# A change to a kernel

A Trainium2 kernel in raw Bass. Each change is traced through the code before it is run; then its result is given, and at the end why.

## The inputs

From the reference program:

~~~python
D_MODEL = 1024
BATCH = 1
SEQ = 256
DEPTH = 1
RET_HEADS = 8
RET_DK = 64
RET_DV = 128
RET_CHUNK = 128
ROPE_BASE = 10000.0
SB_HEADS = 8
SB_DH = 64
SB_BLOCK = 128
PEER_HEADS = 8
N_KEYS = 128
N_EXPERTS = N_KEYS * N_KEYS
PEER_TOPK = 16
PEER_DKEY = 256
PEER_CHUNK = 128
EPS = 1e-6
RET_QK = RET_HEADS * RET_DK
RET_V = RET_HEADS * RET_DV
SB_W = SB_HEADS * SB_DH
IN_SIZES = (RET_QK, RET_QK, RET_V, RET_V, SB_W, SB_W, SB_W, D_MODEL, D_MODEL)
IN_WIDTH = sum(IN_SIZES)
DEPTH_2 = 2
CHUNK = 64
N_MIXERS = 2
N_A_LAYERS = (DEPTH_2 + 1) // 2
N_B_LAYERS = DEPTH_2 // 2
SGU_CHUNK = 2 * CHUNK
SGU_HALF = D_MODEL
SGU_GROUPS = 16
SGU_GROUP_DIM = SGU_HALF // SGU_GROUPS
RWKV_HEAD_DIM = 64
RWKV_HEADS = D_MODEL // RWKV_HEAD_DIM
DECAY_LORA = 64
AAA_LORA = 64
GATE_LORA = 160
GN_EPS = 64e-5
N_SHIFT_MIX = 6
FFN_DIM = 2816
CONV_WIDTH = 3
RMS_EPS = 1e-6
_drawn_inputs = setup_inputs
def setup_inputs(seed=0):
    out = dict(first_inputs(seed))
    for name, value in second_inputs(seed + 1).items():
        if name != "x":
            out[name + "_2"] = value
    return out
def setup_inputs(seed=0):
    import zlib
    import numpy as np
    out = dict(_drawn_inputs(seed))
    spreads = {}
    factors = {'ret_k_norm': 2.995,
     'ret_group_norm': 2.78,
     'sb_q_norm': 3.978,
     'sb_k_norm': 4.257,
     'sgu_b_in_2': 3.666,
     'sgu_g_v_2': 5.213,
     'rwkv_w1_2': 8.0,
     'rwkv_w2_2': 8.0,
     'rwkv_a0_2': 3.331,
     'rwkv_a1_2': 8.0,
     'rwkv_a2_2': 8.0,
     'rwkv_k_k_2': 3.266,
     'rwkv_ln_w_2': 3.01,
     'rwkv_ln_b_2': 7.784,
     'ffn_conv_b_2': 3.216}
    for name, (base, spread) in spreads.items():
        noise = np.random.default_rng([zlib.crc32(name.encode()), seed]).standard_normal(out[name].shape)
        drawn = base * np.exp(spread * noise) if base else spread * noise
        out[name] = __import__('jax').numpy.asarray(drawn.astype(out[name].dtype))
    for name, factor in factors.items():
        out[name] = (out[name] * factor).astype(out[name].dtype)
    return out
~~~

## The kernel

This version passes the check below. Parts that the changes do not touch are left out, as marked.

~~~python
import numpy as np
import concourse.bass as bass
from concourse import mybir
P = 128
D = 1024
KT = D // P
SEQ = 256
TC = SEQ // P
HEADS = 8
DK = 64
DV = 128
N_KEYS = 128
# ... lines 13 to 16 left out
RCH = 64
NRC = SEQ // RCH
PAIRS = 8
# ... lines 20 to 30 left out
RQ, RK, RV, SQ, SK, SV, RG, GA, GB = 0, 512, 1024, 2048, 2560, 3072, 3584, 4608, 5632
# ... lines 32 to 34 left out
CONST_AT = {}
_at = 0
for _n, _w in CONST_PARTS:
    CONST_AT[_n] = (_at, _w)
# ... lines 39 to 44 left out
PARAM_AT = {}
# ... lines 46 to 50 left out
UNIT_W = 2048
RAW_SLOTS = 5
HI_SLOTS = 3
UNIT_PARTS = [("WIN", 26), ("BRET", 4), ("BSB", 2), ("WOUT", 4), ("WQ", 8), ("SV", 4), ("SU", 4), ("WS", 1), ("SOUT", 4),
              ("R", 4), ("K", 4), ("LORA1", 1), ("LORA2", 1), ("V", 4), ("GATE1", 1), ("GATE2", 1), ("WO", 4)]
UNIT_AT = {}
_at = 0
for _n, _w in UNIT_PARTS:
    UNIT_AT[_n] = _at
    _at += _w
N_UNITS = _at
WHOLE_UNITS = [UNIT_AT[_n] for _n in ("WS", "LORA1", "LORA2", "GATE1", "GATE2")]
SPLIT_UNITS = [n for n in range(N_UNITS) if n not in WHOLE_UNITS]
SLOT_OF = [n % RAW_SLOTS if n < UNIT_AT["R"] else (n - UNIT_AT["R"]) % RAW_SLOTS for n in range(N_UNITS)]
BEFORE = [max([m for m in range(n) if SLOT_OF[m] == SLOT_OF[n]], default=None) for n in range(N_UNITS)]
N_WIN = 13
ROWS_RING = 8
# ... lines 68 to 79 stand in the diff
    def __init__(self, eng, sem):
        self.eng, self.sem, self.n = eng, sem, 0
    def mark(self, ins):
        ins.then_inc(self.sem, 1)
        self.n += 1
    def sync(self):
        self.eng.wait_ge(self.sem, self.n)
# ... lines 87 to 89 left out
def build(nc, d_x, d_const, d_param, d_rows, d_ring, d_k12, d_u, d_v, d_up, d_down, d_brow, d_final, d_out, upto=99):
    plan = BankPlan()
    sems = {}
    def S(name):
        if name not in sems:
            sems[name] = nc.alloc_semaphore(name)
        return sems[name]
    base = (nc.sbuf_base + 31) // 32 * 32
    total = (nc.sbuf_base + nc.sbuf_bytes_remaining - base) // 4
    def view(name, at, shape, dt=F32):
        return nc.alloc_sbuf_tensor_at(name, [P] + list(shape), dt, offset=base + 4 * at)
    at = 0
# ... lines 102 to 115 left out
    XN_AT = at - TC * D
    XT = keep("XT", [KT, SEQ])
    XT_AT = at - KT * SEQ
    QK_GAIN_AT = at
    qk_gain = keep("qk_gain", [4, DK])
    stat = keep("stat", [512])
    EXTRA_AT = at
    at += 1536
    RING_AT = at
    SLOT_W = 2 * UNIT_W
    raw_at = [RING_AT + UNIT_W * n for n in range(RAW_SLOTS)]
    unit_raw = [view(f"unit_raw{n}", w, [UNIT_W]) for n, w in enumerate(raw_at)]
    unit_lo = [view(f"unit_lo{n}", w, [UNIT_W], F32R) for n, w in enumerate(raw_at)]
    HI_AT = RING_AT + RAW_SLOTS * UNIT_W
    unit_hi = [view(f"unit_hi{n}", HI_AT + UNIT_W * n, [UNIT_W], F32R) for n in range(HI_SLOTS)]
    ARENA_AT = RING_AT + (RAW_SLOTS + HI_SLOTS) * UNIT_W
# ... lines 132 to 135 left out
    def C(name):
        a, w = CONST_AT[name]
        return const[:, a:a + w]
# ... lines 139 to 142 left out
    ident = C("ident")
    decay = C("decay").rearrange("p (h i) -> p h i", h=HEADS)
    cos, sin = (C(n).rearrange("p (c f) -> p c f", c=TC) for n in ("cos", "sin"))
# ... lines 146 to 164 left out
    Y = proj[:, :, RQ:RQ + 1024]
# ... lines 166 to 205 left out
    MASKS_AT = CONST_AT["up_to"][0]
# ... lines 207 to 243 left out
    as_f32 = lambda t: t[:, :, :].bitcast(F32)
    g_final = b_v
    def unit(name, n, shape=(KT, SEQ), dt=F32):
        return view(name, ARENA_AT + 2048 * n, list(shape), dt)
    XX = unit("XX", 0)
# ... lines 249 to 292 stand in the diff
    raw_loaded = [S(f"raw{i}_loaded") for i in range(RAW_SLOTS)]
    release = {}
    hi_made = {}
    def wait_loaded(eng, n):
        eng.wait_ge(raw_loaded[SLOT_OF[n]], 16 * (SLOT_OF[:n].count(SLOT_OF[n]) + 1))
# ... lines 298 to 308 stand in the diff
    def wait_x(eng, i, cs=range(TC)):
        for c in cs:
            if i == 0:
                eng.wait_ge(S(f"x{c}_loaded"), 16)
            elif i % 2:
                for j in range(2):
                    wait_drained(eng, ({1: "wo", 3: "so", 5: "wo2"}[i], j, c))
            else:
                eng.wait_ge(S("experts_added" if i == 2 else "ffn_added"), {2: 0, 4: 0, 6: 4}[i] + 2 * c + 2)
    def bc(ap, shape):
        return ap.to_broadcast([P] + list(shape))
    with nc.Block() as block:
# ... lines 321 to 336 stand in the diff
                return hi, lo, lambda: pe.wait_ge(S("unit_hi_ready"), h + 1), lambda: pe.wait_ge(S("unit_lo_ready"), h + 1)
            def whole_unit(n):
                wait_loaded(pe, n)
                return unit_raw[SLOT_OF[n]]
# ... lines 341 to 351 left out
            def rows(name, n, j, x_hi_, x_lo_, halves=2, arrived=None):
                outs = [fill((name, j, c)) for c in range(TC)]
                for half in range(halves):
                    hi, lo, wait_hi, wait_lo = parts(n + half, 4)
                    at_ = lambda x, k, c: x[:, 4 * half + k, c * P:(c + 1) * P]
# ... lines 357 to 395 left out
            def heads_turned(s):
                pe.wait_ge(S("qk_ready"), s + 1)
                for g in range(2):
                    o = fill(("qk", s, g))
                    for j in range(4):
                        m, c = 2 * g + j // 2, j % 2
                        at_ = (RQ, RK, SQ, SK)[s] + m * P
# ... lines 403 to 432 left out
            def stick_values(half):
# ... lines 434 to 436 left out
                for h in range(4):
                    r = slice(DK * (h % 2), DK * (h % 2) + DK)
                    at_ = (h // 2) * SEQ
# ... lines 440 to 684 left out
            for x, (name, after) in enumerate((("w2", "lw"), ("a2", "la"))):
                wait_drained(pe, (after,))
                for b in range(4):
                    o = fill((name, b))
                    for m in range(2):
                        at_ = 1024 * x + (2 * b + m) * P
# ... lines 691 to 711 left out
            wait_drained(pe, ("lg",))
            for b in range(4):
                o = fill(("g2", b))
                for m in range(2):
                    at_ = (2 * b + m) * P
                    mm(o[:, m * SEQ:(m + 1) * SEQ], g2[:, at_:at_ + P], lora[:, 2, :], start=True, stop=False)
# ... lines 718 to 848 stand in the diff
                for c in range(NRC):
                    t = nc.tensor.transpose(o[0:DK, c * P:(c + 1) * P], ys[:, c, p, :], ident)
                full(("yt", p), t)
            def yg_arrived(k):
# ... lines 853 to 860 left out
        def _(sp):
            def load(n, free=False):
                if BEFORE[n] is not None and not free:
                    wait_released(sp, BEFORE[n])
                sp.dma_start(unit_raw[SLOT_OF[n]][:, :], d_ring[n]).then_inc(raw_loaded[SLOT_OF[n]], 16)
# ... lines 866 to 874 left out
            last = {1: UNIT_AT["BRET"], 2: UNIT_AT["WQ"]}.get(upto, UNIT_AT["SV"])
# ... lines 876 to 945 left out
            if upto >= 7:
# ... lines 947 to 958 left out
                for c in range(NRC):
                    for par in range(2):
                        src = vtok[RCH * (c % 2):RCH * (c % 2) + RCH, c // 2, :].rearrange("p (m q v) -> p m q v", m=PAIRS, q=2)[:, :, par, :]
# ... lines 962 to 979 left out
        def _(act):
# ... lines 981 to 1019 left out
            def copy(name, dst):
                o = wait_filled(act, name)
                drain(name, A(dst, o[:, :], ACT.Copy))
# ... lines 1023 to 1165 left out
            def feed_forward(l):
                base_ = FBLOCKS * l
                at_ = PARAM_AT[f"conv{l}"]
# ... lines 1169 to 1260 left out
            A(ssT[:, :, :], ssT[:, :, :], ACT.Sqrt).then_inc(S("kk_sd"), 1)
# ... lines 1262 to 1265 left out
            A(sgT[:, :, :], sgT[:, :, :], ACT.Exp, scale=DECAY_SCALE).then_inc(S("exp_ready"), 1)
# ... lines 1267 to 1273 left out
            t.then_inc(S("bonus_scaled"), 1)
            o = wait_filled(act, ("lg",))
            A(lora[:, 2, :], o[:, 0:SEQ], ACT.Sigmoid)
            act.wait_ge(S("lora_zeroed"), 1)
# ... lines 1278 to 1296 stand in the diff
            copy(("y_", NRC - 1), ys[:, NRC - 1, :, :])
            act.wait_ge(S("ys_ms"), 2)
            A(stat[:, last_scale:160], stat[:, last_scale:160], ACT.Sqrt).then_inc(S("ys_sd"), 1)
            units_ahead(UNIT_AT["WO"] + 1)
# ... lines 1301 to 1310 left out
        def _(ve):
            V = nc.vector
            step = Steps(ve, S("dve_steps"))
            V.memset(warm[:, :], 1.0).then_inc(S("warm_ready"), 1)
            def norm_rows(i):
                wait_x(ve, i)
                ve.wait_ge(S("norm_ss"), 2 * i + 2)
                V.tensor_scalar(stat[:, 16 + 2 * i:18 + 2 * i], stat[:, 2 * i:2 * i + 2], 1.0 / D, EPS, ALU.mult, ALU.add).then_inc(S("norm_ms"), 1)
# ... lines 1319 to 1332 left out
            def lo_of(name, dst, hi, gain=None):
                o = wait_filled(ve, name)
                ve.wait_ge(S("turned_hi"), hi_made[name])
                for m in range(2):
                    src = o[:, m * SEQ:(m + 1) * SEQ]
# ... lines 1338 to 1343 left out
            def norm_split(i, gain, x_lo_):
                for b in range(4):
                    two = slice(2 * b, 2 * b + 2)
                    lo_of(("xt", i, b), x_lo_[:, two, :], x_hi[:, two, :], (gain, 2 * b))
            def copy(name, dst):
                o = wait_filled(ve, name)
                drain(name, V.tensor_copy(dst, o[:, :]))
# ... lines 1351 to 1361 left out
            def heads_view(s):
                at_ = (RQ, RK, SQ, SK)[s]
                return proj[:, :, at_:at_ + 512].rearrange("p c (h d) -> p c h d", h=HEADS)
            def head_norm(s):
# ... lines 1366 to 1384 left out
                x1, x2 = x[:, :, :, 0:half], x[:, :, :, half:DK]
# ... lines 1386 to 1424 left out
                V.tensor_copy(stat[:, 480:481], C("ones")[:, 0:1]).then_inc(S("stick_log_ready"), 1)
# ... lines 1426 to 1547 left out
            step.mark(V.tensor_copy(iota_bank[:, 0:N_KEYS], C("iota")))
            step(V.tensor_copy(ones_bank[:, :], bc(C("ones")[:, 0:1], [512])))
# ... lines 1550 to 1636 left out
            def feed_forward(l):
                base_ = FBLOCKS * l
                at_ = PARAM_AT[f"conv{l}"]
# ... lines 1640 to 1704 left out
            V.tensor_tensor_scan(flat(clT), starts[:, :], flat(sgT), 0.0, ALU.mult, ALU.add).then_inc(S("cl_ready"), 1)
            ve.wait_ge(S("cl_ready"), 1)
            V.tensor_tensor(sgT[:, :, :], clT[:, :, :], sgT[:, :, :], ALU.subtract).then_inc(S("cl_before_ready"), 1)
            for b in range(4):
                o = wait_filled(ve, ("kn", b))
                drain(("kn", b), V.tensor_scalar(ssT[:, 2 * b:2 * b + 2, :], o[:, :].rearrange("p (m t) -> p m t", m=2), 1e-24, None, ALU.max))
            ve.wait_ge(S("rate_ready"), 1)
            V.tensor_tensor(kfT[:, :, :], kT[:, :, :], rateT[:, :, :], ALU.mult).then_inc(S("kf_ready"), 1)
            ve.wait_ge(S("kk_sd"), 1)
            step(V.reciprocal(ssT[:, :, :], ssT[:, :, :]))
            V.tensor_tensor(kkT[:, :, :], kkT[:, :, :], ssT[:, :, :], ALU.mult).then_inc(S("kk_ready"), 1)
# ... lines 1716 to 1719 left out
            step.mark(V.scalar_tensor_tensor(kkT[:, :, :], kkT[:, :, :], -1.0, sgT[:, :, :], ALU.mult, ALU.mult))
            step.mark(V.tensor_copy(dec_end, decT[:, :, :].rearrange("p m (c t) -> p m c t", t=RCH)[:, :, :, RCH - 1]))
            ve.wait_ge(S("bonus_ready"), 1)
            step.mark(V.tensor_tensor(rT[:, :, :], rT[:, :, :], decT[:, :, :], ALU.mult))
# ... lines 1724 to 1746 stand in the diff
                step(V.tensor_reduce(each(64, c), ys[:, c, :, :], AX, ALU.add))
                V.tensor_scalar(each(64, c), each(64, c), 1.0 / DK, None, ALU.mult).then_inc(S("rows_mean_ready"), 1)
# ... lines 1749 to 1805 stand in the diff
            ve.wait_ge(S("ln_loaded"), 32)
            scale = stat[:, 96:128].rearrange("p (c m) -> p c m", c=NRC)
            def rows_variance(cs):
                w = slice(PAIRS * cs.start, PAIRS * cs.stop)
                V.tensor_scalar(stat[:, 128:160][:, w], stat[:, 96:128][:, w], 1.0 / DK, GN_EPS, ALU.mult, ALU.add).then_inc(S("ys_ms"), 1)
            def rows_scaled(cs, turn):
# ... lines 1812 to 1814 left out
                ve.wait_ge(S("rows_shift_ready"), cs.stop)
                for h in range(2):
                    m = slice(h * PAIRS // 2, (h + 1) * PAIRS // 2)
                    step(V.tensor_tensor(ys[:, cs, m, :], ys[:, cs, m, :], bc(scale[:, cs, m].unsqueeze(3), [cs.stop - cs.start, PAIRS // 2, DK]), ALU.mult))
                    V.tensor_tensor(ys[:, cs, m, :], ys[:, cs, m, :], vst[:, cs, m, :], ALU.add).then_inc(S("ys_ready"), 1)
            step.sync()
            early, late = slice(0, NRC - 1), slice(NRC - 1, NRC)
# ... lines 1822 to 1825 left out
            ve.wait_ge(S("rows_mean_ready"), NRC)
# ... lines 1827 to 1837 left out
            for p in range(PAIRS):
                o = wait_filled(ve, ("yt", p))
                src = o[0:DK, :].rearrange("v (c q t) -> v c q t", c=NRC, q=2)
# ... lines 1841 to 1855 left out
        def _(g):
# ... lines 1857 to 1901 left out
                    lo_up(i * 2 + 2, 0)
                    lo_down(i * 2 + 1, 1)
                lo_down(FBLOCKS - 1, 0)
            feed_forward(0)
# ... lines 1906 to 1911 stand in the diff
            units_lo(UNIT_AT["WO"])
            g.wait_ge(S("kf_ready"), 1)
# ... lines 1914 to 1930 stand in the diff
                y = ys[:, c, :, :]
                g.wait_ge(S("rows_mean_ready"), c + 1)
                mean = stat[:, 64 + PAIRS * c:64 + PAIRS * (c + 1)]
                step(TT(y, y, bc(mean.unsqueeze(2), [PAIRS, DK]), ALU.subtract))
                TT(ysq[:, c, :, :], y, y, ALU.mult).then_inc(S("rows_squared"), 1)
                g.wait_ge(S("rows_squared"), c + 1)
                step(TT(y, y, ln_w[:, :, :], ALU.mult))
            def rows_shift(c):
                wait_filled(g, ("y_", c))
                wait_drained(g, ("bo", c))
# ... lines 1941 to 1967 stand in the diff
            units_lo(N_UNITS)
            if upto >= 8:
                feed_forward(1)
def _constants():
    out = np.zeros((P, CONST_W), np.float32)
    def put(name, a):
        at, w = CONST_AT[name]
# ... lines 1975 to 1999 left out
def _layout(inputs):
    f = {k: np.asarray(v) for k, v in inputs.items()}
    z = np.float32
    def tiles(w, width=512):
# ... lines 2004 to 2006 left out
    rq, rk, rv, rg, sq, sk, sv, ga, gb = np.split(w_in, np.cumsum([512, 512, 1024, 1024, 512, 512, 512, 1024])[:8], axis=1)
# ... lines 2008 to 2011 left out
    for unit, n, at in ((lora1, "rwkv_w1_2", 0), (lora1, "rwkv_a1_2", 512), (gate1, "rwkv_g1_2", 0)):
# ... lines 2013 to 2064 left out
~~~

## The check

Each version is built for the chip and then run in the instruction-level simulator with its race detector on. The run must end, and the outputs must be finite and agree with the reference within bounds. A version can fail by a data race, a semaphore race, a deadlock, NaN or inf, wrong values, a read of memory that it has not written, or a refusal by the build. The simulator fills memory that was never written with NaN and refuses most reads of bytes that still belong to an earlier tile.

## Change 1, to the kernel above

~~~diff
--- before.py
+++ after.py
@@ -68,12 +68,14 @@
 class BankPlan:
     def __init__(self):
         self.uses = [0] * 8
+        self.fills = [0] * 8
         self.at = {}
         self.next = 0
-    def take(self, name):
+    def take(self, name, fills=1):
         b = self.next
         self.next = (b + 1) % 8
-        self.at[name] = (b, self.uses[b])
+        self.fills[b] += fills
+        self.at[name] = (b, self.uses[b], self.fills[b])
         self.uses[b] += 1
         return self.at[name]
 class Steps:
@@ -249,44 +251,53 @@
     MX = [unit("MX0", 1), unit("MX1", 2)]
     mx_lo = [unit("mx_lo0", 1, dt=F32R), unit("mx_lo1", 2, dt=F32R)]
     mx_hi = [unit("mx_hi0", 7, dt=F32R), unit("mx_hi1", 9, dt=F32R)]
-    rT, kT, sgT, aaT, gT = (unit(n, 3 + i) for i, n in enumerate(("rT", "kT", "sgT", "aaT", "gT")))
+    r_k_a = unit("r_k_a", 3, (3, KT, SEQ))
+    rT, kT, kkT = (r_k_a[:, i, :, :] for i in range(3))
+    sgT, aaT, gT = unit("sgT", 9), unit("aaT", 6), unit("gT", 7)
     vst = unit("vst", 8, (NRC, PAIRS, DK))
     bonusT = unit("bonusT", 0)
     vtok = XN
-    kkT, ssT, kfT, rateT = unit("kkT", 9), unit("ssT", 8), kT, bonusT
+    ssT, kfT, rateT = unit("ssT", 8), kT, bonusT
     clT = view("clT", DECAY_AT, [KT, SEQ])
     starts = view("starts", BROW_AT, [KT * SEQ])
     decT = clT
     incT = view("incT", XT_AT, [KT, SEQ])
     one_less_ka = stat[:, 360:360 + KT]
     lora = view("lora", EXTRA_AT, [4, SEQ])
-    spare_at = [raw_at[SLOT_OF[UNIT_AT["WO"] + i // 2]] + 1024 * (i % 2) for i in range(8)]
-    def twice(name, at_, i):
-        return [view(f"{name}{n}", w, [PAIRS, P]) for n, w in enumerate((at_, spare_at[i]))]
-    bd_a, bd_r = twice("bd_a", ARENA_AT + 2048 * 1, 0), twice("bd_r", ARENA_AT + 2048 * 1 + 1024, 1)
-    bd_b, bd_k, bd_n = (view(n, ARENA_AT + w, [PAIRS, P]) for n, w in (("bd_b", 2048 * 2), ("bd_k", 2048 * 2 + 1024), ("bd_n", 2048 * 5)))
-    BD = [bd_a[0], bd_r[0], bd_b, bd_k, bd_n, bd_a[1], bd_r[1]]
-    kslot = [HI_AT + 1024 * i for i in range(6)] + [raw_at[(SLOT_OF[UNIT_AT["WO"]] + 4) % RAW_SLOTS] + 1024 * i for i in range(2)]
-    m_xd, m_yd, m_ex, m_x2, m_y2, m_x4, m_y4 = (
-        view(n, kslot[i], [PAIRS, P]) for i, n in enumerate(("m_xd", "m_yd", "m_ex", "m_x2", "m_y2", "m_x4", "m_y4")))
-    m_r = twice("m_r", kslot[7], 2)
-    ak, rb = twice("ak", XT_AT, 3), twice("rb", XT_AT + 1024, 4)
-    rk_, btok = twice("rk_", XN_AT, 5), twice("btok", XN_AT + 1024, 6)
-    ktok = twice("ktok", ARENA_AT + 2048 * 5 + 1024, 7)
-    st8 = view("st8", EXTRA_AT, [PAIRS, DK])
-    rhs8 = view("rhs8", EXTRA_AT + 512, [PAIRS, DK])
-    u8 = view("u8", EXTRA_AT + 1024, [PAIRS, DK])
+    by_head = lambda name, at_, n=1: view(name, at_, [PAIRS, DK] if n == 1 else [PAIRS, n, DK])
+    chunk_at = [RING_AT + 3584 * c for c in range(NRC)]
+    rb_x = [by_head(f"rb_x{c}", w, 2) for c, w in enumerate(chunk_at)]
+    rk_ak = [by_head(f"rk_ak{c}", w + 1024, 2) for c, w in enumerate(chunk_at)]
+    m_inv, btok, ktok = ([by_head(f"{n}{c}", w + 2048 + 512 * i) for c, w in enumerate(chunk_at)] for i, n in enumerate(("m_inv", "btok", "ktok")))
+    SPARE_AT = RING_AT + 3584 * NRC
+    assert SPARE_AT + 1024 + 512 <= ARENA_AT
+    lane_at = [[ARENA_AT + 2048 + 512 * i for i in range(6)], [XN_AT + 512 * i for i in range(6)],
+               [ARENA_AT + 2048 * 9 + 512 * i for i in range(4)] + [SPARE_AT, SPARE_AT + 512]]
+    m_ex, m_y, m_x2, m_y2, m_x4, m_y4 = ([by_head(f"{n}{e}", w[i]) for e, w in enumerate(lane_at)] for i, n in enumerate(("m_ex", "m_y", "m_x2", "m_y2", "m_x4", "m_y4")))
+    st = [by_head("st0", EXTRA_AT), by_head("st1", SPARE_AT + 1024)]
+    rhs8 = by_head("rhs8", EXTRA_AT + 512)
+    u8 = by_head("u8", EXTRA_AT + 1024)
+    COMPACT_AT = CONST_AT["cos"][0]
+    iu_su, iu_su16 = (view(n, COMPACT_AT + P * i, [2, DK]) for i, n in enumerate(("iu_su", "iu_su16")))
+    eu_c, sl16_c = (view(n, COMPACT_AT + 2 * P + DK * i, [DK]) for i, n in enumerate(("eu_c", "sl16_c")))
+    assert COMPACT_AT + 3 * P <= MASKS_AT
+    ident_c = view("ident_c", CONST_AT["iota"][0], [DK])
+    compact = [(iu_su[:, 0, :], "iu"), (iu_su[:, 1, :], "su"), (iu_su16[:, 0, :], "iu"), (iu_su16[:, 1, :], "su16"),
+               (eu_c[:, :], "eu"), (sl16_c[:, :], "sl16"), (ident_c[:, :], "ident")]
     ys = const[:, DECAY_AT:DECAY_AT + 2048].rearrange("p (c m v) -> p c m v", c=NRC, m=PAIRS)
     ygT = unit("ygT", 0)
     yg_lo, yg_hi = unit("yg_lo", 0, dt=F32R), unit("yg_hi", 2, dt=F32R)
     ysq = view("ysq", BROW_AT, [NRC, PAIRS, DK])
     dec_end = stat[:, 256:256 + 32].rearrange("p (m c) -> p m c", m=PAIRS)
     bonus = stat[:, 320:320 + 32].rearrange("p (c m) -> p c m", c=NRC)
-    def bd_sources(c):
-        return (bd_a[c % 2], kkT), (bd_r[c % 2], rT), (bd_b, aaT), (bd_k, kfT), (bd_n, bonusT)
-    def bd_block(dst, src, c, par):
-        r = slice(DK * par, DK * par + DK)
-        return dst[r, :, RCH * par:RCH * par + RCH], src[r, :, c * RCH:(c + 1) * RCH]
+    def head(par):
+        return slice(DK * par, DK * par + DK)
+    def of_chunk(t, c):
+        return lambda r, p: t[r, p, c * RCH:(c + 1) * RCH]
+    def by_pair(t):
+        return lambda r, p: t[r, p, :]
+    def part_of(t, i):
+        return lambda r, p: t[r, p, i, :]
     PS = [nc.alloc_psum_tensor(f"bank{b}", [P, 512], F32) for b in range(8)]
     filled = [S(f"bank{b}_filled") for b in range(8)]
     drained = [S(f"bank{b}_drained") for b in range(8)]
@@ -298,11 +309,11 @@
     def wait_released(eng, n):
         eng.wait_ge(*release[n])
     def wait_filled(eng, name):
-        b, k = plan.at[name]
-        eng.wait_ge(filled[b], k + 1)
+        b, _, fills = plan.at[name]
+        eng.wait_ge(filled[b], fills)
         return PS[b]
     def wait_drained(eng, name):
-        b, k = plan.at[name]
+        b, k, _ = plan.at[name]
         eng.wait_ge(drained[b], k + 1)
     def drain(name, ins):
         ins.then_inc(drained[plan.at[name][0]], 1)
@@ -321,16 +332,16 @@
         @block.tensor
         def _(pe):
             mm = nc.tensor.matmul
-            def fill(name):
-                b, k = plan.take(name)
+            def fill(name, fills=1):
+                b, k, _ = plan.take(name, fills)
                 if k:
                     pe.wait_ge(drained[b], k)
                 return PS[b]
             def full(name, ins):
                 ins.then_inc(filled[plan.at[name][0]], 1)
             def release_when_filled(n, name):
-                b, k = plan.at[name]
-                release[n] = (filled[b], k + 1)
+                b, _, fills = plan.at[name]
+                release[n] = (filled[b], fills)
             def parts(n, kt):
                 h = SPLIT_UNITS.index(n)
                 hi, lo = (w[:, :].rearrange("p (k n) -> p k n", k=kt) for w in (unit_hi[h % HI_SLOTS], unit_lo[SLOT_OF[n]]))
@@ -718,131 +729,157 @@
                     t = mm(o[:, m * SEQ:(m + 1) * SEQ], g2[:, 1024 + at_:1024 + at_ + P], lora[:, 3, :], start=False, stop=True)
                 full(("g2", b), t)
             release_when_filled(UNIT_AT["GATE2"], ("g2", 3))
-            def products_half(b, name, lhs, rhs):
-                o = fill(name + (b,))
-                for j in range(4):
-                    t = mm(o[:, j * P:(j + 1) * P], lhs[:, 4 * b + j, :], rhs[:, 4 * b + j, :], start=True, stop=True)
-                full(name + (b,), t)
-            def turned_half(b, name, src):
-                o = fill(name + (b,))
-                for j in range(4):
-                    t = nc.tensor.transpose(o[:, j * P:(j + 1) * P], src[:, 4 * b + j, :], ident)
-                full(name + (b,), t)
-            def turned_of(name, src, result, c):
+            def full_by_heads(name, last):
+                for t in last:
+                    full(name, t)
+            def add_products(o, lhs, rhs, ps=range(PAIRS), width=DK, first=True, last=True, closed=True):
+                ends = [None, None]
+                for i, p in enumerate(ps):
+                    for par in range(2):
+                        r = head(par)
+                        start = first and (closed or i == 0)
+                        ends[par] = mm(o[r, i * width:(i + 1) * width], lhs(r, p), rhs(r, p), start=start, stop=last, skip_group_check=not closed)
+                return ends
+            def products(name, lhs, rhs):
+                full_by_heads(name, add_products(fill(name, 2), lhs, rhs))
+            def wide_products(name, lhs, rhs):
                 for b in range(2):
-                    wait_drained(pe, (name, c, b))
-                    turned_half(b, (result, c), src)
-            def products(name, lhs, rhs):
+                    full_by_heads(name + (b,), add_products(fill(name + (b,), 2), lhs, rhs, range(4 * b, 4 * b + 4), 2 * DK))
+            ident_of = lambda r, p: ident[r, r]
+            r_and_a = lambda c: lambda r, p: r_k_a[r, 0:3:2, p, c * RCH:(c + 1) * RCH]
+            a_of, r_of, b_of, k_of, n_of = (lambda c, t=t: of_chunk(t, c) for t in (kkT, rT, aaT, kfT, bonusT))
+            xd_of, ak_of = (lambda c, t=t: part_of(t[c], 1) for t in (rb_x, rk_ak))
+            rb_of, rk_of = (lambda c, t=t: part_of(t[c], 0) for t in (rb_x, rk_ak))
+            inv_of, bt_of, kt_of = (lambda c, t=t: by_pair(t[c]) for t in (m_inv, btok, ktok))
+            v_of = lambda c: lambda r, p: vst[r, c, p, :]
+            def made(c, *names):
+                for n in names:
+                    wait_drained(pe, (n, c))
+            def x_and_y(c):
+                products(("y", c), a_of(c), b_of(c))
+                wide_products(("x", c), b_of(c), r_and_a(c))
+            def squares(c, e):
+                made(c, "y")
                 for b in range(2):
-                    products_half(b, name, lhs, rhs)
-            def turned(name, src):
+                    wait_drained(pe, ("x", c, b))
+                products(("x2", c), by_pair(m_y[e]), xd_of(c))
+                products(("y2", c), xd_of(c), by_pair(m_y[e]))
+            def fourths(c, e):
+                made(c, "x2", "y2")
+                products(("x4", c), by_pair(m_y2[e]), by_pair(m_x2[e]))
+                products(("y4", c), by_pair(m_x2[e]), by_pair(m_y2[e]))
+                pe.wait_ge(S("r1_ready"), c + 1)
+                products(("r2", c), by_pair(m_y2[e]), inv_of(c))
+            def eighths(c, e):
+                made(c, "x4", "y4")
+                products(("y8", c), by_pair(m_x4[e]), by_pair(m_y4[e]))
+                made(c, "r2")
+                products(("r3", c), by_pair(m_y4[e]), inv_of(c))
+            def blocks_done(c):
+                made(c, "y8", "r3")
+                products(("r4", c), xd_of(c), inv_of(c))
+            def blocks_turned(c):
+                made(c, "r4")
+                products(("q", c), inv_of(c), ident_of)
+            def across(c, e):
+                made(c, "q")
+                products(("m", c), by_pair(m_x2[e]), by_pair(m_ex[e]))
+                products(("mT", c), by_pair(m_ex[e]), by_pair(m_x2[e]))
+            def across_squared(c, e):
+                made(c, "mT")
+                products(("w", c), by_pair(m_y2[e]), inv_of(c))
+                made(c, "m")
+                products(("m2t", c), by_pair(m_y[e]), by_pair(m_y2[e]))
+            def inverse(c, e):
+                made(c, "m2t", "w")
+                products(("tt", c), by_pair(m_x4[e]), inv_of(c))
+            def k_with_both(c):
+                wide_products(("ka", c), k_of(c), r_and_a(c))
+            def by_token(c):
+                products(("bt", c), b_of(c), ident_of)
+                products(("kt", c), k_of(c), ident_of)
+            def bonus_sums(c):
+                o = fill(("bo", c), 2)
+                full_by_heads(("bo", c), add_products(o, n_of(c), lambda r, p: C("ones")[r, 0:1], width=1))
+            def step_rhs(c):
                 for b in range(2):
-                    turned_half(b, name, src)
-            def both(name):
-                for b in range(2):
-                    wait_drained(pe, name + (b,))
+                    wait_drained(pe, ("ka", c, b))
+                o = fill(("rhs", c), 2)
+                add_products(o, ak_of(c), v_of(c), closed=False, last=False)
+                if c:
+                    pe.wait_ge(S("state_ready"), c)
+                full_by_heads(("rhs", c), add_products(o, a_of(c), by_pair(st[c % 2]), closed=False, first=False))
+            def step_u(c):
+                made(c, "tt", "rhs")
+                products(("u", c), inv_of(c), by_pair(rhs8))
+            def step_add(c):
+                made(c, "kt", "bt")
+                o = fill(("ds", c), 2)
+                add_products(o, kt_of(c), v_of(c), closed=False, last=False)
+                made(c, "u")
+                full_by_heads(("ds", c), add_products(o, bt_of(c), by_pair(u8), closed=False, first=False))
+            def step_out(c):
+                o = fill(("y_", c), 2)
+                add_products(o, r_of(c), by_pair(st[c % 2]), closed=False, last=False)
+                add_products(o, rk_of(c), v_of(c), closed=False, first=False, last=False)
+                made(c, "u")
+                full_by_heads(("y_", c), add_products(o, rb_of(c), by_pair(u8), closed=False, first=False))
             pe.wait_ge(S("vst_loaded"), 16 * 8)
             pe.wait_ge(S("state_zeroed"), 1)
-            def half_of(b, c, after, outs):
-                for n in after:
-                    wait_drained(pe, (n, c, b))
-                for n, lhs, rhs in outs:
-                    products_half(b, (n, c), lhs, rhs)
-            def step_rhs(c):
-                s = c % 2
-                for n in ("ak", "rb", "rk", "bt", "kt"):
-                    both((n, c))
-                if c:
-                    pe.wait_ge(S("state_ready"), c)
-                o = fill(("rhs", c))
-                for p in range(PAIRS):
-                    w = slice(p * DK, (p + 1) * DK)
-                    mm(o[:, w], bd_a[s][:, p, :], st8[:, p, :], start=True, stop=False)
-                    t = mm(o[:, w], ak[s][:, p, :], vst[:, c, p, :], start=False, stop=True)
-                full(("rhs", c), t)
-            def step_u(c):
-                both(("tt", c))
-                wait_drained(pe, ("rhs", c))
-                o = fill(("u", c))
-                for p in range(PAIRS):
-                    w = slice(p * DK, (p + 1) * DK)
-                    t = mm(o[:, w], m_r[c % 2][:, p, :], rhs8[:, p, :], start=True, stop=True)
-                full(("u", c), t)
-            def step_add(c):
-                s = c % 2
-                wait_drained(pe, ("u", c))
-                o = fill(("ds", c))
-                for p in range(PAIRS):
-                    w = slice(p * DK, (p + 1) * DK)
-                    mm(o[:, w], btok[s][:, p, :], u8[:, p, :], start=True, stop=False)
-                    t = mm(o[:, w], ktok[s][:, p, :], vst[:, c, p, :], start=False, stop=True)
-                full(("ds", c), t)
-            out_bank = []
-            def step_out(c, half):
-                s = c % 2
-                wait_drained(pe, ("u", c))
-                if half == 0:
-                    out_bank.append(fill(("y_", c)))
-                o = out_bank[-1]
-                for p in range(half * PAIRS // 2, (half + 1) * PAIRS // 2):
-                    w = slice(p * DK, (p + 1) * DK)
-                    mm(o[:, w], bd_r[s][:, p, :], st8[:, p, :], start=True, stop=False)
-                    mm(o[:, w], rb[s][:, p, :], u8[:, p, :], start=False, stop=False)
-                    t = mm(o[:, w], rk_[s][:, p, :], vst[:, c, p, :], start=False, stop=True)
-                if half:
-                    full(("y_", c), t)
-            for c in range(NRC):
-                a_, r_, inv = bd_a[c % 2], bd_r[c % 2], m_r[c % 2]
-                pe.wait_ge(S("bd_ready"), c + 1)
-                products(("x", c), bd_b, a_)
-                products(("ak", c), bd_k, a_)
-                products(("rb", c), bd_b, r_)
-                turned_of("x", m_xd, "y", c)
-                products(("rk", c), bd_k, r_)
-                turned(("bt", c), bd_b)
-                turned(("kt", c), bd_k)
-                o = fill(("bo", c))
-                for p in range(PAIRS):
-                    t = mm(o[:, p:p + 1], bd_n[:, p, :], C("ones")[:, 0:1], start=True, stop=True)
-                full(("bo", c), t)
-                for b in range(2):
-                    half_of(b, c, ("y",), (("x2", m_yd, m_xd),))
-                if c:
-                    step_rhs(c - 1)
-                turned_of("x2", m_x2, "y2", c)
-                for b in range(2):
-                    half_of(b, c, ("y2",), (("x4", m_y2, m_x2),))
-                for b in range(2):
-                    pe.wait_ge(S("r1_ready"), 2 * c + b + 1)
-                    half_of(b, c, (), (("r2", m_y2, inv),))
-                turned_of("x4", m_x4, "y4", c)
-                if c:
-                    step_u(c - 1)
-                for b in range(2):
-                    half_of(b, c, ("y4",), (("y8", m_x4, m_y4),))
-                    half_of(b, c, ("r2",), (("r3", m_y4, inv),))
-                for b in range(2):
-                    half_of(b, c, ("y8", "r3"), (("r4", m_xd, inv),))
-                if c:
-                    step_add(c - 1)
-                turned_of("r4", inv, "q", c)
-                if c:
-                    step_out(c - 1, 0)
-                for b in range(2):
-                    half_of(b, c, ("q",), (("m", m_x2, m_ex),))
-                if c:
-                    step_out(c - 1, 1)
-                turned_of("m", m_yd, "mt", c)
-                for b in range(2):
-                    half_of(b, c, ("mt",), (("m2t", m_yd, m_y2),))
-                for b in range(2):
-                    half_of(b, c, ("m2t",), (("v1", m_x4, inv),))
-                for b in range(2):
-                    half_of(b, c, ("v1",), (("tt", m_y2, inv),))
-            step_rhs(NRC - 1)
-            step_u(NRC - 1)
-            for half in range(2):
-                step_out(NRC - 1, half)
+            pe.wait_ge(S("chunks_ready"), 1)
+            first = range(3)
+            for c in first:
+                x_and_y(c)
+            for c in first:
+                squares(c, c)
+            for c in first:
+                fourths(c, c)
+            for c in first:
+                eighths(c, c)
+            for c in first:
+                blocks_done(c)
+            k_with_both(0)
+            for c in first:
+                blocks_turned(c)
+            k_with_both(1)
+            for c in first:
+                across(c, c)
+            for c in first:
+                across_squared(c, c)
+            k_with_both(2)
+            for c in first:
+                inverse(c, c)
+            for c in first:
+                by_token(c)
+                bonus_sums(c)
+            c = NRC - 1
+            x_and_y(c)
+            step_rhs(0)
+            squares(c, 0)
+            step_u(0)
+            fourths(c, 0)
+            step_add(0)
+            eighths(c, 0)
+            step_out(0)
+            blocks_done(c)
+            step_rhs(1)
+            blocks_turned(c)
+            k_with_both(c)
+            step_u(1)
+            across(c, 0)
+            step_add(1)
+            across_squared(c, 0)
+            step_out(1)
+            step_rhs(2)
+            inverse(c, 0)
+            by_token(c)
+            step_u(2)
+            bonus_sums(c)
+            step_add(2)
+            step_out(2)
+            step_rhs(3)
+            step_u(3)
+            step_out(3)
             for p in range(PAIRS):
                 pe.wait_ge(S("ys_ready"), 2 * p // PAIRS + 3)
                 o = fill(("yt", p))
@@ -1278,19 +1315,52 @@
             drain(("lg",), A(lora[0:32, 3, :], o[0:32, SEQ:2 * SEQ], ACT.Sigmoid))
             for b in range(4):
                 copy(("g2", b), gT[:, 2 * b:2 * b + 2, :])
-            for c in range(NRC):
-                def half_copy(b, name, dst):
-                    copy((name, c, b), dst[:, 4 * b:4 * b + 4, :])
-                for name, dst in (("y", (m_yd,) * 2), ("bt", btok), ("kt", ktok)):
-                    for b in range(2):
-                        half_copy(b, name, dst[c % 2])
+            first = range(3)
+            def copies(cs, name, dst):
+                for c in cs:
+                    copy((name, c), dst(c))
+            lane = lambda c: c % 3
+            of = lambda t: lambda c: t[lane(c)][:, :, :]
+            kept = lambda t: lambda c: t[c][:, :, :]
+            def out_rows(c):
+                copy(("y_", c), ys[:, c, :, :])
+            def squares(cs):
+                for c in cs:
+                    copies([c], "x2", of(m_x2))
+                    copies([c], "y2", of(m_y2))
+            def fourths(cs):
+                for c in cs:
+                    copies([c], "x4", of(m_x4))
+                    copies([c], "y4", of(m_y4))
+            def eighths(cs):
+                copies(cs, "y8", lambda c: rb_x[c][:, :, 1, :])
+            def by_token(c):
+                copies([c], "bt", kept(btok))
+                copies([c], "kt", kept(ktok))
+            def bonus_sums(c):
                 o = wait_filled(act, ("bo", c))
                 drain(("bo", c), A(bonus[:, c, :], o[:, 0:PAIRS], ACT.Copy))
-                for name, dst in (("x2", m_x2), ("y2", m_y2), ("x4", m_x4), ("y4", m_y4), ("y8", m_xd), ("q", m_x2), ("mt", m_y2), ("m2t", m_x4)):
-                    if name == "mt" and c:
-                        copy(("y_", c - 1), ys[:, c - 1, :, :])
-                    for b in range(2):
-                        half_copy(b, name, dst)
+            squares(first)
+            fourths(first)
+            eighths(first)
+            copies(first, "q", of(m_x2))
+            copies(first, "mT", of(m_y2))
+            copies(first, "m2t", of(m_x4))
+            for c in first:
+                by_token(c)
+                bonus_sums(c)
+            last = range(NRC - 1, NRC)
+            squares(last)
+            fourths(last)
+            eighths(last)
+            out_rows(0)
+            copies(last, "q", of(m_x2))
+            copies(last, "mT", of(m_y2))
+            copies(last, "m2t", of(m_x4))
+            out_rows(1)
+            by_token(NRC - 1)
+            bonus_sums(NRC - 1)
+            out_rows(2)
             last_scale = 128 + PAIRS * (NRC - 1)
             act.wait_ge(S("ys_ms"), 1)
             A(stat[:, 128:last_scale], stat[:, 128:last_scale], ACT.Sqrt).then_inc(S("ys_sd"), 1)
@@ -1724,23 +1794,18 @@
             step.mark(V.tensor_tensor(kfT[:, :, :], kfT[:, :, :], incT[:, :, :], ALU.mult))
             step.sync()
             ve.wait_ge(S("bonus_scaled"), 1)
-            V.tensor_copy(stat[:, 481:482], C("ones")[:, 0:1]).then_inc(S("bd_free"), 1)
-            for n, (dst, src) in enumerate(bd_sources(0)):
-                ve.wait_ge(S("bd_zeroed"), n + 1)
-                for par in range(2):
-                    t = V.tensor_copy(*bd_block(dst, src, 0, par))
-            t.then_inc(S("bd_ready"), 1)
-            quad = lambda o: o[:, :].rearrange("p (j n) -> p j n", j=4)
+            V.tensor_copy(stat[:, 481:482], C("ones")[:, 0:1]).then_inc(S("chunks_ready"), 1)
             eight = lambda o: o[:, :].rearrange("p (m v) -> p m v", m=PAIRS)
+            lane = lambda c: c % 3
             def step_copy(c, name, dst):
                 o = wait_filled(ve, (name, c))
                 drain((name, c), V.tensor_copy(dst[:, :, :], eight(o)))
             def step_state(c):
-                wait_filled(ve, ("y_", c))
                 o = wait_filled(ve, ("ds", c))
-                drain(("ds", c), V.tensor_tensor(st8[:, :, :], eight(o), st8[:, :, :], ALU.add))
+                new = st[(c + 1) % 2][:, :, :]
+                drain(("ds", c), V.tensor_tensor(new, eight(o), st[c % 2][:, :, :], ALU.add))
                 wait_drained(ve, ("ds", c))
-                V.tensor_tensor(st8[:, :, :], st8[:, :, :], bc(dec_end[:, :, c:c + 1], [PAIRS, DK]), ALU.mult).then_inc(S("state_ready"), 1)
+                V.tensor_tensor(new, new, bc(dec_end[:, :, c:c + 1], [PAIRS, DK]), ALU.mult).then_inc(S("state_ready"), 1)
             each = lambda a, c: stat[:, a + PAIRS * c:a + PAIRS * (c + 1)]
             def rows_mean(c):
                 wait_drained(ve, ("y_", c))
@@ -1749,57 +1814,74 @@
             def rows_squares(c):
                 ve.wait_ge(S("rows_squared"), c + 1)
                 step.mark(V.tensor_reduce(each(96, c), ysq[:, c, :, :], AX, ALU.add))
-            for c in range(NRC):
-                inv = m_r[c % 2]
-                def masked(b, name, *dst):
+            def masked(c, name, dst, mask):
+                o = wait_filled(ve, (name, c))
+                drain((name, c), V.tensor_tensor(dst[:, :, :], eight(o), bc(mask[:, :].unsqueeze(1), [PAIRS, DK]), ALU.mult))
+            def masked_pairs(c, name, dst, masks, across=None):
+                for b in range(2):
                     o = wait_filled(ve, (name, c, b))
-                    for n, (d, mask) in enumerate(dst):
-                        t = V.tensor_tensor(d[:, 4 * b:4 * b + 4, :], quad(o), bc(C(mask).unsqueeze(1), [4, P]), ALU.mult)
-                        if n == len(dst) - 1:
-                            drain((name, c, b), t)
-                        else:
-                            step.mark(t)
-                def summed(b, name, after=None):
-                    o = wait_filled(ve, (name, c, b))
-                    if after:
-                        wait_drained(ve, (after, c, b))
-                    r = inv[:, 4 * b:4 * b + 4, :]
-                    drain((name, c, b), V.tensor_tensor(r, quad(o), r, ALU.add))
-                def half_copy(b, name, dst):
-                    o = wait_filled(ve, (name, c, b))
-                    drain((name, c, b), V.tensor_copy(dst[:, 4 * b:4 * b + 4, :], quad(o)))
-                for b in range(2):
-                    masked(b, "x", (m_xd, "su16"), (m_ex, "eu"))
-                step.sync()
-                for b in range(2):
+                    two = o[:, :].rearrange("p (j n v) -> p j n v", j=4, n=2)
                     h = slice(4 * b, 4 * b + 4)
-                    V.tensor_tensor(inv[:, h, :], m_xd[:, h, :], bc(ident.unsqueeze(1), [4, P]), ALU.add).then_inc(S("r1_ready"), 1)
-                for name, dst, mask in (("ak", ak, "su"), ("rb", rb, "iu"), ("rk", rk_, "iu")):
-                    for b in range(2):
-                        masked(b, name, (dst[c % 2], mask))
-                if c:
-                    step_copy(c - 1, "rhs", rhs8)
-                ve.wait_ge(S("r1_ready"), 2 * c + 2)
-                for b in range(2):
-                    summed(b, "r2")
-                if c:
-                    step_copy(c - 1, "u", u8)
-                for b in range(2):
-                    summed(b, "r3", "r2")
-                for b in range(2):
-                    summed(b, "r4", "r3")
-                for b in range(2):
-                    half_copy(b, "m", m_yd)
-                if c:
-                    step_state(c - 1)
-                for b in range(2):
-                    summed(b, "v1", "r4")
-                for b in range(2):
-                    summed(b, "tt", "v1")
-                if c >= 1:
-                    rows_mean(c - 1)
-                if c >= 2:
-                    rows_squares(c - 2)
+                    t = V.tensor_tensor(dst[:, h, :, :], two, bc(masks[:, :, :].unsqueeze(1), [4, 2, DK]), ALU.mult)
+                    if across is not None:
+                        step.mark(t)
+                        t = V.tensor_tensor(across[:, h, :], two[:, :, 1, :], bc(eu_c[:, :].unsqueeze(1), [4, DK]), ALU.mult)
+                    drain((name, c, b), t)
+            def x_and_y(c):
+                masked(c, "y", m_y[lane(c)], sl16_c)
+                masked_pairs(c, "x", rb_x[c], iu_su16, across=m_ex[lane(c)])
+            def k_with_both(c):
+                masked_pairs(c, "ka", rk_ak[c], iu_su)
+            def summed(c, name, after=None):
+                o = wait_filled(ve, (name, c))
+                if after:
+                    wait_drained(ve, (after, c))
+                r = m_inv[c][:, :, :]
+                drain((name, c), V.tensor_tensor(r, eight(o), r, ALU.add))
+            ve.wait_ge(S("compact_ready"), len(compact))
+            first = range(3)
+            for c in first:
+                x_and_y(c)
+            for c in first:
+                ve.wait_ge(S("r1_ready"), c + 1)
+                summed(c, "r2")
+            for c in first:
+                summed(c, "r3", "r2")
+            for c in first:
+                summed(c, "r4", "r3")
+            k_with_both(0)
+            k_with_both(1)
+            for c in first:
+                step_copy(c, "m", m_y[lane(c)])
+            for c in first:
+                summed(c, "w", "r4")
+            k_with_both(2)
+            for c in first:
+                summed(c, "tt", "w")
+            c = NRC - 1
+            x_and_y(c)
+            step_copy(0, "rhs", rhs8)
+            step_copy(0, "u", u8)
+            ve.wait_ge(S("r1_ready"), c + 1)
+            summed(c, "r2")
+            step_state(0)
+            summed(c, "r3", "r2")
+            summed(c, "r4", "r3")
+            step_copy(1, "rhs", rhs8)
+            k_with_both(c)
+            step_copy(1, "u", u8)
+            step_copy(c, "m", m_y[lane(c)])
+            step_state(1)
+            summed(c, "w", "r4")
+            step_copy(2, "rhs", rhs8)
+            summed(c, "tt", "w")
+            step_copy(2, "u", u8)
+            rows_mean(0)
+            step_state(2)
+            rows_mean(1)
+            rows_squares(0)
+            rows_mean(2)
+            rows_squares(1)
             step_copy(NRC - 1, "rhs", rhs8)
             step_copy(NRC - 1, "u", u8)
             rows_squares(NRC - 2)
@@ -1906,6 +1988,9 @@
             if upto < 7:
                 return
             nc.gpsimd.memset(lora[:, 3, :], 0.0).then_inc(S("lora_zeroed"), 1)
+            g.wait_ge(S("masks_loaded"), 16)
+            for dst, name in compact:
+                nc.gpsimd.tensor_tensor(dst, C(name)[:, 0:DK], C(name)[:, DK:P], ALU.add).then_inc(S("compact_ready"), 1)
             nc.gpsimd.memset(starts[:, :], 1.0).then_inc(S("starts_ones"), 1)
             g.wait_ge(S("starts_ones"), 1)
             nc.gpsimd.memset(starts[:, :].rearrange("p (n t) -> p n t", t=RCH)[:, :, 0:1], 0.0).then_inc(S("starts_ready"), 1)
@@ -1914,17 +1999,8 @@
             for b in range(4):
                 wait_drained(g, ("r", b))
             nc.gpsimd.tensor_tensor(bonusT[:, :, :], rT[:, :, :], kfT[:, :, :], ALU.mult).then_inc(S("bonus_ready"), 1)
-            for n, t in enumerate(BD):
-                if n == 0:
-                    for c in range(TC):
-                        wait_filled(g, ("v", 1, c))
-                elif n == 2:
-                    wait_filled(g, ("lg",))
-                elif n == 4:
-                    g.wait_ge(S("bd_free"), 1)
-                nc.gpsimd.memset(t[:, :, :], 0.0).then_inc(S("bd_zeroed"), 1)
             wait_filled(g, ("g2", 3))
-            nc.gpsimd.memset(st8[:, :, :], 0.0).then_inc(S("state_zeroed"), 1)
+            nc.gpsimd.memset(st[0][:, :, :], 0.0).then_inc(S("state_zeroed"), 1)
             step = Steps(g, S("pool_steps"))
             TT = nc.gpsimd.tensor_tensor
             def rows_centred(c):
@@ -1941,27 +2017,14 @@
                 step(TT(vst[:, c, :, :], vst[:, c, :, :], bc(bonus[:, c, :].unsqueeze(2), [PAIRS, DK]), ALU.mult))
                 TT(vst[:, c, :, :], vst[:, c, :, :], ln_b[:, :, :], ALU.add).then_inc(S("rows_shift_ready"), 1)
             g.wait_ge(S("ln_loaded"), 32)
-            g.wait_ge(S("bd_zeroed"), len(BD))
-            for c in range(1, NRC):
-                wait_filled(g, ("bo", c - 1))
-                wait_filled(g, ("rk", c - 1, 1))
-                early, late = [], []
-                for dst, src in bd_sources(c):
-                    (late if dst in (bd_a[c % 2], bd_r[c % 2]) else early).append((dst, src))
-                for dst, src in early:
-                    for par in range(2):
-                        nc.gpsimd.tensor_copy(*bd_block(dst, src, c, par))
-                if c >= 2:
-                    wait_filled(g, ("y_", c - 2))
-                for dst, src in late:
-                    for par in range(2):
-                        t = nc.gpsimd.tensor_copy(*bd_block(dst, src, c, par))
-                t.then_inc(S("bd_ready"), 1)
-                if c >= 2:
-                    g.wait_ge(S("bd_ready"), c + 1)
-                    rows_shift(c - 2)
-                    rows_centred(c - 2)
-            for c in (NRC - 2, NRC - 1):
+            def first_sum(c):
+                for b in range(2):
+                    wait_drained(g, ("x", c, b))
+                TT(m_inv[c][:, :, :], rb_x[c][:, :, 1, :], bc(ident_c[:, :].unsqueeze(1), [PAIRS, DK]), ALU.add).then_inc(S("r1_ready"), 1)
+            g.wait_ge(S("compact_ready"), len(compact))
+            for c in range(NRC):
+                first_sum(c)
+            for c in range(NRC):
                 if c < NRC - 1:
                     rows_centred(c)
                 rows_shift(c)
~~~

### Trace

1. Hunks in order.
   - BankPlan: a cumulative `fills` count per bank; `at` becomes a triple.
   - Buffers: `rT, kT, kkT` become slices of `r_k_a` (units 3-5). `sgT` goes to unit 9. Block-diagonal buffers give way to per-head ones in the ring, XN/XT, units 1, 2 and 9. Compact masks go over `cos` and `iota`.
   - `wait_filled`, `wait_drained`, `fill` and `release_when_filled` take the triple.
   - PE: half-array products, chunks 0-2 side by side, chunk 3 interleaved with the recurrence.
   - ACT and DVE: copies and sums in a new order.
   - Pool: builds the masks and `m_inv`; `bd_*` semaphores go.

2. Fill counts. `full_by_heads` increments once on each head half's last matmul, two in all, and `take(name, 2)` adds 2. A bank with an old fill total n gives `fills = n+2`, so a consumer waits for both halves. `drained` still counts one per use, and `drain` increments once. `b, k, _` matches the triple. The counts agree.

3. Ring space. Chunks start at 0, 3584, 7168 and 10752 words; the last ends at 14336. `st1` ends at 14336+1536 = 15872, below 16384. Within a chunk: 1024 + 1024 + 3·512 = 3584. Compact masks use 2·128 + 2·64 = 384 = 3P, asserted below `MASKS_AT`. No overlap.

4. Can the WO loads or hi copies overwrite live ring data? Raw slots end at word 10240 and hold chunks 0, 1 and most of 2. These are last read by `step_out(2)`. Chunk 3 and the spare area lie in the hi slots. ACT's `units_ahead(UNIT_AT["WO"] + 1)` follows `ys_ms` reaching 2, and the late rows need `("y_", 3)`. The SP's waits for WO are left out. The old spares in the same slots held `bd_r[1]`, read by the last output step, and no new SP line is shown. Nothing printed puts a load earlier.

5. Other lanes. Lane 0 fills 3072 words of units 1-2. Lane 1 covers XN and half of XT: `vtok` is finished by `vst_loaded` at 128, and `incT` is last read by DVE before `step.sync()`. Lane 2 starts in unit 9, where `sgT` is last read by the `scalar_tensor_tensor` into `kkT`, also before `chunks_ready`. `sgT` now shares unit 9 with `mx_hi1`; the mixer lines that fix its last reader are left out, though the w2 products come later than the K unit in UNIT_PARTS.

6. Matmul legality. `mm(o[r, ...], lhs(r, p), rhs(r, p))` with r = 0:64 or 64:128 has K = M = 64, and both operands and output start at 0 or 64, positions that the Trainium skill's TensorE page allows. The two row tiles write different quadrants of a bank, so the collision between row tiles on one bank and quadrant does not arise.

7. Do accumulations lose their partial sums? With `closed=False`, `start` is true only at i = 0 for each half. By the Trainium skill's PSUM page that clears bits over the bank for the two quadrants written. At i = 1..7 the bits are clear, so the first write overwrites; the second and third passes have `first=False` and add. `closed=True` products write each column once, so repeated clears lose nothing.

8. Operand order. `r_k_a[r, 0:3:2, p, ...]` gives rT then kkT, so part 0 is rb (iu) and part 1 is xd (su16), with eu applied to part 1 for `m_ex`. For `ka`, part 0 is rk (iu), part 1 ak (su). The 3-D moving operand has 2·64 = 128 columns, matching `width=2 * DK`.

9. Algebra. `y` is a·b transposed against x, masked by sl16. x2 = y.T@xd = x²; y2 = xd.T@y = y². r2 adds x²·inv, r3 adds x⁴·inv, and r4, through y8 stored in xd, adds x⁸·inv. q = inv.T, m = inv·ex, mT = ex.T·inv.T. w gives (I+m)inv; m2t = (m²).T; tt adds m² times that. The old order added m² first and m after; the factors commute. Values agree.

10. Does y8 overwrite xd while Pool reads it in `first_sum`? `fourths` waits `r1_ready` at c+1 before r2, and y8 is issued later, so ACT's copy follows Pool's read. Similarly `m` enters `m_y` after PE's squares, `q` enters `m_x2` after fourths, and `m2t` enters `m_x4` after eighths; PE completes matmuls in program order.

11. Lane 0 for chunk 3. `x_and_y(3)` fills banks after `m2t` 0 and `tt` 0 were issued, so DVE's new `m_y[0]` and `m_ex[0]` follow the old reads.

12. State. `step_state(0)` writes st1 from st0. `step_state(1)` writes st0 after ds1 is full, later on PE than `step_out(0)`. `step_state(2)` writes st1 after ds2, later than `step_out(1)`. `rhs8` and `u8` are single, yet `step_u(1)` comes after `step_out(0)` and `step_u(2)` after `step_out(1)`. `rows_shift(c)` alters `vst` after y_ c is full, and `step_add(c)` precedes it.

13. Deadlock over banks. PE starts y0, x00, x01, y1, x10, x11, y2, x20; the ninth fill, x21, needs y0, which DVE drains first. Middle: r4 0-2, ka0, q 0-2, ka1, m/mT, w/m2t, ka2, tt; DVE takes r4, ka0, ka1, m, w, ka2, tt and ACT q, mT, m2t, both in PE's order. End: DVE takes y3, x3, rhs0, u0, r2, ds0, r3, r4, rhs1, ka3, u1, m, ds1, w, rhs2, tt, u2; ACT takes x2, y2, x4, y4, y8, y_0, q, mT, m2t, y_1, bt, kt, bo, y_2. Both follow PE. DVE's `rows_mean(0)` before ds2 needs only y_0 drained, which ACT does early. Pool's four `first_sum` need only x drained.

14. Masks. Folding columns 0:64 and 64:128 by addition is right for block-diagonal masks. DVE and Pool wait `compact_ready` at 7. Where "sl16" is listed and where `masks_loaded` is incremented are left out. Pool waits for it before `units_lo(UNIT_AT["WO"])`, so an SP load queued behind units needing those lo parts would hang; the printed lines show no such placement. The `iota` bytes were copied by DVE long before; rope's tables were last needed in the first layer.

15. Operands: Pool touches SBUF only, each DVE operation has at most one PSUM input, and the masked pairs have three free dimensions. Legal.

16. Weighing. No printed line gives a fault. The riskiest new access is y8 over xd while Pool sums it, closed by `pe.wait_ge(S("r1_ready"), c + 1)`. What remains lies in unseen lines: the mask load's place on its queue (a hang), then `sgT` on unit 9 (a race). The forecast is a pass.

Verdict before the run: it passes the check (chance of passing: 79 in 100).

### Result

The version passed the check. It also gave the right result on a Trainium2 chip.

## Why change 1 passed

A near version failed with a data race:

~~~text
RaceCondition: Single-core race (core 0)
READ(const_49) without proper synchronization with prior op WRITE(const_49) which is Pool instruction #382, but this READ is only synchronized with Pool instructions through #381.
Prior Instruction I-14055 :  PL TensorTensor wait:S[rows_squared]>=3 out=[dt.float32@const_49_set+1408:[[3712, 128], [1, 512]]] in=[dt.float32@const_49_set+1408:[[3712, 128], [1, 512]], dt.float32@ln_w_125_set:[[512, 128], [1, 512]]] op=AluOpType.mult  update:S[pool_steps]++1
[cut]
~~~

From that version to this one:

~~~diff
--- before.py
+++ after.py
@@ -2026,7 +2026,7 @@
                 first_sum(c)
             for c in range(NRC):
-                rows_shift(c)
                 if c < NRC - 1:
                     rows_centred(c)
+                rows_shift(c)
             units_lo(N_UNITS)
             if upto >= 8:
~~~

The pass could most easily have broken at the Pool's closing loop, which the change rewrote. `rows_centred(c)` rewrites `ys` in place, ending with `step(TT(y, y, ln_w[:, :, :], ALU.mult))`. That product increments only `pool_steps`. The VectorE reader, `rows_scaled`, gates its `ys` product on `ve.wait_ge(S("rows_shift_ready"), cs.stop)`, which is 3 for `early`. So the count must come after the `ln_w` product.

In the passing version `rows_shift(c)` follows `rows_centred(c)`. Its third increment is therefore queued behind chunk 2's stepped product.

The near version calls `rows_shift(c)` first, so count 3 arrives before chunk 2 is centred. Its message names Pool #382 as the `ln_w` product that waits `S[rows_squared]>=3`, hence chunk 2. The reader is covered only through #381, likely the squaring product known through `rows_squared`. The reader itself is not printed; it is likely the first `ys` product in `rows_scaled`.

The kernel before the change also called `rows_centred(2)` before `rows_shift(2)`. Its shift-first pairs were chunks 0 and 1, which chunk 2's later count covered.

The deciding rule, from the code and the message, is that a wait covers Pool work only through the instruction whose increment it counts. The near version on a chip: not run.

The trace in hindsight. The forecast was right, but the trace never tested the line that the near version breaks: the order of `rows_centred(c)` and `rows_shift(c)` on the Pool. Step 12 touches `rows_shift` only for `vst`, and step 13 treats the Pool only for `first_sum`. The verdict rested on step 13's queue orders and step 10's closing of y8, both of which recount correctly.



Steps 4, 5 and 14 leaned on left-out lines: the WO load waits, the last reader of `mx_hi1`, and where `masks_loaded` is incremented. The simulator and chip results settle that the mask load does not hang. The clean simulator run found no race on unit 9 or in the ring.

To carry over. When a change reorders calls on the producing engine, find the semaphore that the consumer actually waits on and check that its increment still comes after every write the consumer needs, including a write that signals only a private step counter.
